# A change to a kernel

A Trainium2 kernel in raw Bass. Each change is traced through the code before it is run; then its result is given, and at the end why.

## The inputs

From the reference program:

~~~python
D_MODEL = 1024
BATCH = 1
SEQ = 1024
DEPTH = 1
DEC_BATCH = 8
DEC_SEQ = 4
PAST_LEN = 2048
PAGE_SIZE = 128
HEAD_DIM = 64
MIX_WIDTH = D_MODEL
DIFF_HEADS = MIX_WIDTH // (4 * HEAD_DIM)
DIFF_WIDTH = DIFF_HEADS * 2 * HEAD_DIM
DIL_WIDTH = MIX_WIDTH - DIFF_WIDTH
DIL_HEADS = DIL_WIDTH // HEAD_DIM
DIL_CONFIGS = ((128, 1), (512, 4), (2048, 16))
MAX_WINDOW = max(w for w, _ in DIL_CONFIGS)
PROJ_WIDTH = 3 * DIFF_WIDTH + 3 * DIL_WIDTH
ROPE_THETA = 10000.0
ATTN_SCALE = HEAD_DIM ** -0.5
Q_BLOCK = 128
N_KEYS = 128
N_EXPERTS = N_KEYS * N_KEYS
PEER_HEADS = 8
PEER_QDIM = 256
PEER_TOPK = 16
PEER_BLOCK = 128
NORM_EPS = 1e-6
SUBLN_EPS = 1e-5
NEG_INF = -1e30
kernel_name = "hymba_diffattn_dilated_peer_adaln_step"
_drawn_inputs = setup_inputs
def setup_inputs(seed: int = 0) -> dict:
    key = jax.random.key(seed)
    ks = jax.random.split(key, 24)
    f32 = jnp.float32
    n_pages = PAST_LEN // PAGE_SIZE
    n_used = DEC_BATCH * n_pages
    n_pool = n_used + max(1, n_used // 4)
    win_buf = min(MAX_WINDOW, PAST_LEN)
    def nrm(k, shape, s=1.0):
        return jax.random.normal(k, shape, f32) * s
    page_table = jax.random.permutation(ks[6], n_pool)[:n_used].reshape(DEC_BATCH, n_pages).astype(jnp.int32)
    return {
        "x_prompt": nrm(ks[0], (BATCH, SEQ, D_MODEL)),
        "x_sample": nrm(ks[1], (DEC_BATCH, DEC_SEQ, D_MODEL)),
        "cache_k_diff": nrm(ks[2], (DEPTH, n_pool, PAGE_SIZE, DIFF_HEADS, 2 * HEAD_DIM)),
        "cache_v_diff": nrm(ks[3], (DEPTH, n_pool, PAGE_SIZE, DIFF_HEADS, 2 * HEAD_DIM)),
        "state_k_win": nrm(ks[4], (DEPTH, DEC_BATCH, win_buf, DIL_HEADS, HEAD_DIM)),
        "state_v_win": nrm(ks[5], (DEPTH, DEC_BATCH, win_buf, DIL_HEADS, HEAD_DIM)),
        "page_table": page_table,
        "c_prompt": nrm(ks[7], (BATCH, D_MODEL)),
        "c_sample": nrm(ks[8], (DEC_BATCH, D_MODEL)),
        "ada_w": nrm(ks[9], (DEPTH, D_MODEL, 6 * D_MODEL), D_MODEL ** -0.5),
        "ada_b": nrm(ks[10], (DEPTH, 6 * D_MODEL), 0.01),
        "norm_attn_g": 1.0 + nrm(ks[11], (DEPTH, D_MODEL), 0.01),
        "norm_ffn_g": 1.0 + nrm(ks[12], (DEPTH, D_MODEL), 0.01),
        "w_in": nrm(ks[13], (DEPTH, D_MODEL, PROJ_WIDTH), D_MODEL ** -0.5),
        "w_o": nrm(ks[14], (DEPTH, MIX_WIDTH, D_MODEL), MIX_WIDTH ** -0.5),
        "diff_lambda": nrm(ks[15], (DEPTH, 4, HEAD_DIM), 0.1),
        "diff_subln_g": 1.0 + nrm(ks[16], (DEPTH, 2 * HEAD_DIM), 0.01),
        "peer_wq": nrm(ks[17], (DEPTH, D_MODEL, PEER_HEADS * PEER_QDIM), D_MODEL ** -0.5),
        "peer_keys": nrm(ks[18], (DEPTH, PEER_HEADS, 2, N_KEYS, PEER_QDIM // 2), (PEER_QDIM // 2) ** -0.5),
        "peer_u": nrm(ks[19], (DEPTH, N_EXPERTS, D_MODEL), D_MODEL ** -0.5),
        "peer_v": nrm(ks[20], (DEPTH, N_EXPERTS, D_MODEL), PEER_HEADS ** -0.5),
        "final_norm_g": 1.0 + nrm(ks[21], (D_MODEL,), 0.01),
    }
def setup_inputs(seed=0):
    import zlib
    import numpy as np
    out = dict(_drawn_inputs(seed))
    spreads = {}
    factors = {'ada_b': 3.217,
     'norm_attn_g': 6.442,
     'norm_ffn_g': 23.991,
     'diff_subln_g': 38.915,
     'final_norm_g': 29.862}
    for name, (base, spread) in spreads.items():
        noise = np.random.default_rng([zlib.crc32(name.encode()), seed]).standard_normal(out[name].shape)
        drawn = base * np.exp(spread * noise) if base else spread * noise
        out[name] = __import__('jax').numpy.asarray(drawn.astype(out[name].dtype))
    for name, factor in factors.items():
        out[name] = (out[name] * factor).astype(out[name].dtype)
    return out
~~~

## The kernel

This version passes the check below. Parts that the changes do not touch are left out, as marked.

~~~python
import math
from contextlib import ExitStack
import concourse.bass as bass
import numpy as np
from concourse import mybir
ACT = mybir.ActivationFunctionType
ALU = mybir.AluOpType
AX = mybir.AxisListType
F32 = mybir.dt.float32
F32R = mybir.dt.float32r
U32 = mybir.dt.uint32
I32 = mybir.dt.int32
ds = bass.ds
P = 128
D = 1024
KC = D // P
TP = 1024
NT = TP // P
NSEQ, SQ = 8, 4
TS = NSEQ * SQ
T = TP + TS
GROUP = 512
PROJ = 6 * GROUP
HD = 64
CH = GROUP // P
PAST = 2048
PAGES = PAST // P
NCOND = 1 + NSEQ
NMOD = 6 * KC
SCALE = HD ** -0.5
# ... lines 31 to 33 left out
NK = 128
PH = 8
TOPK = 16
# ... lines 37 to 40 left out
NBD, WD = 2, DT // 2
GTK = T - DT
GP = NT - ND
STEPS = GP * P + TS
class Steps:
    def __init__(self, nc, name):
        self.sem, self.base, self.n, self.per = nc.alloc_semaphore(name), 0, 0, 0
    def now(self):
        return self.base + self.n
    def turn(self, i, per):
        self.start, self.n, self.per = self.now(), 0, per
        self.base = self.start + i * per
    def turned(self, turns):
        assert self.n == self.per, (self.n, self.per)
        self.base, self.n = self.start + turns * self.per, 0
def step(eng, steps, instruction):
    instruction.then_inc(steps.sem, 1)
    steps.n += 1
    eng.wait_ge(steps.sem, steps.now())
def hold(eng, passed):
    eng.sem_inc(passed, 1)
def host_tables():
# ... lines 63 to 75 left out
    row, part = np.arange(P) % SQ, np.arange(P) // TS
# ... lines 77 to 81 left out
    halves = np.stack([1 - second, second], axis=1).astype(np.float32)
# ... lines 83 to 91 left out
def modulation(nc, io, keep):
    NB = NMOD // CH
    SLOTS = 4
    with ExitStack() as ctx:
        def sb(name, shape, dt=F32):
            return ctx.enter_context(nc.sbuf_tensor(name, shape, dt))
# ... lines 98 to 100 left out
        rows = sb("m_rows", [P, P])
# ... lines 102 to 108 left out
        pT = ctx.enter_context(nc.psum_tensor("m_pT", [P, 512], F32))
        pL = ctx.enter_context(nc.psum_tensor("m_pL", [P, 512], F32))
        pX = ctx.enter_context(nc.psum_tensor("m_pX", [P, 2, 512], F32))
        pM = ctx.enter_context(nc.psum_tensor("m_pM", [P, SLOTS, 512], F32))
# ... lines 113 to 117 left out
        turned = nc.alloc_semaphore("m_turned")
        turned_out = nc.alloc_semaphore("m_turned_out")
# ... lines 120 to 127 left out
        held = nc.alloc_semaphore("m_held")
# ... lines 129 to 131 left out
        with nc.Block() as block:
# ... lines 133 to 167 left out
            def _(pe):
# ... lines 169 to 178 left out
                with pe.Fori(0, NB // SLOTS) as i:
                    for u in range(SLOTS):
                        pe.wait_ge(w_in[u], 16 * i + 16)
                        for k in range(KC):
                            mm = nc.tensor.matmul(pM[0:NCOND, u, :], cT[:, k, :], wada[:, u, k, :],
# ... lines 184 to 188 left out
                        for c in range(CH):
                            tr = nc.tensor.transpose(pX[:, u % 2, c * NCOND:(c + 1) * NCOND],
# ... lines 191 to 229 left out
def project(nc, io, keep):
    ORDER = (2, 5, 0, 1, 3, 4)
    ROPE = (0, 1, 3, 4)
    with ExitStack() as ctx:
        def sb(name, shape, dt=F32):
            return ctx.enter_context(nc.sbuf_tensor(name, shape, dt))
# ... lines 236 to 245 left out
        rows = sb("p_rows", [P, 6, GROUP])
# ... lines 247 to 249 left out
        pj = ctx.enter_context(nc.psum_tensor("p_pj", [P, 6, GROUP], F32))
# ... lines 251 to 257 left out
        turned = nc.alloc_semaphore("p_turned")
# ... lines 259 to 264 left out
        win_out = nc.alloc_semaphore("p_win_out")
# ... lines 266 to 271 left out
        with nc.Block() as block:
            @block.sync
            def _(sp):
# ... lines 275 to 279 left out
                with sp.Fori(0, NT) as i:
                    store(i, P, i * P)
                    for g, name in ks.items():
                        sp.dma_start(flat(name + "_prompt")[ds(i * P, P), :], rows[:, g]).then_inc(stored, 16)
                store(NT, TS, TP)
                sp.dma_start(flat("k_diff_sample"), rows[:TS, 1]).then_inc(stored, 16)
                sp.dma_start(flat("v_diff_sample"), rows[:TS, 2]).then_inc(stored, 16)
                sp.wait_ge(stored, 80 * (NT + 1) + 48)
                for g, name in ((4, "k_win_sample"), (5, "v_win_sample")):
                    sp.dma_start(io[name][0, :, PAST - SQ:PAST].rearrange("b q h e -> b q (h e)"),
                                 io["s_proj"][TP:T, g * GROUP:(g + 1) * GROUP]
# ... lines 291 to 293 left out
            def _(pool):
                pool.dma_start(x[:], xp[0:P, :]).then_inc(x_in, 16)
                pool.dma_start(rope[:, 0], io["t_rope"][0:P, :]).then_inc(rope_in, 16)
                with pool.Fori(1, NT) as i:
                    pool.wait_ge(xn_done, i)
                    pool.dma_start(x[:], xp[ds(i * P, P), :]).then_inc(x_in, 16)
                    pool.wait_ge(rope_rows, 4 * i + 4)
                    pool.dma_start(rope[:, 0], io["t_rope"][ds(i * P, P), :]).then_inc(rope_in, 16)
# ... lines 302 to 304 left out
                pool.dma_start(rope[:TS, 0], io["t_rope"][TP:T, :]).then_inc(rope_in, 16)
            @block.scalar
            def _(act):
                act.sem_inc(v_rows, 2)
                def prepare(i, w):
# ... lines 310 to 314 left out
                    nc.scalar.activation(xn[:w], x[:w], ACT.Copy, scale=rstd[:w]).then_inc(xn_done, 1)
                def tile(i, w, ahead):
                    act.wait_ge(proj_done, 6 * i + 6)
                    for n in range(2):
                        act.wait_ge(turned, 2 * i + n + 1)
                        if w == P:
                            for k in range(4 * n, 4 * n + 4):
                                h = nc.scalar.activation(hT[:, k, :], tp[:, k, :], ACT.Identity,
                                                         bias=keep.mod[:, SHIFT1 * KC + k, 0:1],
# ... lines 324 to 327 left out
                    for n, g in enumerate((2, 5)):
                        act.wait_ge(proj_done, 6 * i + n + 7)
                        act.wait_ge(stored, 80 * i + 80)
                        nc.scalar.activation(rows[:w, g], pj[:w, g], ACT.Copy).then_inc(v_rows, 1)
                prepare(0, P)
                with act.Fori(0, NT - 1) as i:
                    for n in range(WIN_SHARES // (NT - 1)):
                        copy_window(act, io, "k", i * (WIN_SHARES // (NT - 1)) + n).then_inc(win_out, 16)
# ... lines 336 to 338 left out
                act.wait_ge(win_out, 16 * WIN_SHARES)
            @block.tensor
            def _(pe):
                pe.sem_inc(proj_done, 6)
                def turn_rows(i, w):
                    pe.wait_ge(xn_done, i + 1)
                    for k in range(KC):
                        t = nc.tensor.transpose(tp[:, k, :w], xn[:w, k * P:(k + 1) * P], keep.ident[:w, :w])
                        if k % 4 == 3:
                            t.then_inc(turned, 1)
                def tile(i, w, ahead):
                    pe.wait_ge(h_done, 2 * i + 2)
                    for n, g in enumerate(ORDER):
# ... lines 352 to 357 left out
                        for k in range(KC):
                            mm = nc.tensor.matmul(pj[:w, g], hT[:, k, :w], win[:, k, g * GROUP:(g + 1) * GROUP],
                                                  start=(k == 0), stop=(k == KC - 1))
                        mm.then_inc(proj_done, 1)
                turn_rows(0, P)
                with pe.Fori(0, NT - 1) as i:
# ... lines 364 to 367 left out
            def _(v):
                v.sem_inc(rope_rows, 4)
                def norm(i, w):
                    v.wait_ge(squared, i + 1)
                    nc.vector.tensor_scalar(ms[:w], ss[:w], 1.0 / D, EPS, ALU.mult, ALU.add).then_inc(mean_done, 1)
                    v.wait_ge(root_done, i + 1)
                    nc.vector.reciprocal(rstd[:w], rms[:w]).then_inc(rstd_done, 1)
                def rotate(i, w):
                    v.wait_ge(rope_in, 16 * i + 16)
                    v.wait_ge(stored, 80 * i + 80)
                    for n, g in enumerate(ROPE):
                        v.wait_ge(proj_done, 6 * i + 9 + n)
                        src = pj[:w, g].rearrange("p (h t e) -> p h t e", t=2, e=HD // 2)
                        a = tA[:w].rearrange("p (h e) -> p h e", e=HD)
                        b = tB[:w].rearrange("p (h t e) -> p h t e", t=2, e=HD // 2)
                        cos = rope[:w, 0, 0:HD].unsqueeze(1).to_broadcast([w, 8, HD])
                        nsin = rope[:w, 0, HD:HD + 32].unsqueeze(1).to_broadcast([w, 8, HD // 2])
                        sin = rope[:w, 0, HD + 32:2 * HD].unsqueeze(1).to_broadcast([w, 8, HD // 2])
                        nc.vector.tensor_tensor(a, pj[:w, g].rearrange("p (h e) -> p h e", e=HD), cos, ALU.mult)
                        nc.vector.tensor_tensor(b[:, :, 0], src[:, :, 1], nsin, ALU.mult)
                        step(v, dve, nc.vector.tensor_tensor(b[:, :, 1], src[:, :, 0], sin, ALU.mult))
                        nc.vector.tensor_tensor(rows[:w, g], tA[:w], tB[:w], ALU.add).then_inc(rope_rows, 1)
                        v.wait_ge(rope_rows, 4 * i + 5 + n)
                norm(0, P)
                with v.Fori(0, NT - 1) as i:
                    dve.turn(i, 4)
                    norm(i + 1, P)
                    rotate(i, P)
                dve.turned(NT - 1)
                norm(NT, TS)
                rotate(NT - 1, P)
                for n in range(2):
                    v.wait_ge(turned, 2 * NT + n + 1)
                    for k in range(4 * n, 4 * n + 4):
                        hv = hT[:, k, 0:TS].rearrange("p (b q) -> p b q", b=NSEQ)
                        step(v, dve, nc.vector.tensor_tensor(hv, tp[:, k, 0:TS].rearrange("p (b q) -> p b q", b=NSEQ),
                                                             seq_bcast(keep.gs1[:, k, 1:NCOND]), ALU.mult))
                        h = nc.vector.tensor_tensor(hv, hv, seq_bcast(keep.mod[:, SHIFT1 * KC + k, 1:NCOND]), ALU.add)
                    h.then_inc(h_done, 1)
                rotate(NT, TS)
WIN_SHARES = 28
WIN_SHARE = (PAST - SQ) // WIN_SHARES
assert WIN_SHARES * WIN_SHARE == PAST - SQ
def copy_window(eng, io, t, j):
    old = io[f"state_{t}_win"][0].rearrange("b r h e -> b (r h e)")
    new = io[f"{t}_win_sample"][0].rearrange("b r h e -> b (r h e)")
    n = WIN_SHARE * GROUP
# ... lines 415 to 600 stand in the diff
                    for u in range(2):
                        copy_window(pool, io, "v", 2 * i + u).then_inc(win_out[u], 16)
                        pool.wait_ge(win_out[u], 16 * i + 16)
NBK = 3
W = T // NBK
WP = TP - 2 * W
def by_seq(ap):
    return ap.rearrange("p (b q) -> p b q", b=NSEQ)
def sample_attn(nc, io, keep):
    R = 2 * CH * SQ
    NB = P // R
    KEYS = PAST // NB
    PB = KEYS // P
    UNITS = 2 * NSEQ
    SW = KEYS + SQ
    with ExitStack() as ctx:
        def sb(name, shape, dt=F32):
            return ctx.enter_context(nc.sbuf_tensor(name, shape, dt))
        bias = sb("s_bias", [P, 2, SW])
        gsel = sb("s_gsel", [P, R])
        pages = sb("s_pages", [1, NSEQ * PAGES], I32)
        vnew = sb("s_vnew", [SQ, GROUP])
        newT = sb("s_newT", [P, 2, 2 * CH, TS])
        kv = sb("s_kv", [P, 2, PAGES, 2 * GROUP])
        qd = sb("s_qd", [P, 2, CH * (R + 2 * SQ)])
        S = sb("s_S", [P, SW])
        AT = sb("s_AT", [P, PB, P])
# ... lines 628 to 631 left out
        mx = sb("s_mx", [P, UNITS])
        nmx = sb("s_nmx", [P, UNITS])
        sums = sb("s_sums", [P, UNITS])
# ... lines 635 to 638 left out
        pS = ctx.enter_context(nc.psum_tensor("s_pS", [P, 2 * 512], F32))
        pT = ctx.enter_context(nc.psum_tensor("s_pT", [P, PB, P], F32))
        pO = ctx.enter_context(nc.psum_tensor("s_pO", [P, 2, GROUP], F32))
        pA = ctx.enter_context(nc.psum_tensor("s_pA", [P, 512], F32))
        NEW = KEYS
# ... lines 644 to 651 left out
        scored = nc.alloc_semaphore("s_scored")
        max_done = nc.alloc_semaphore("s_max_done")
        exp_done = nc.alloc_semaphore("s_exp_done")
        probs_turned = nc.alloc_semaphore("s_probs_turned")
        probs_out = nc.alloc_semaphore("s_probs_out")
        mixed = nc.alloc_semaphore("s_mixed")
        mixed_out = nc.alloc_semaphore("s_mixed_out")
# ... lines 659 to 667 left out
        with nc.Block() as block:
            @block.sync
            def _(sp):
                sp.dma_start(pages[:], io["page_table"].rearrange("b g -> (b g)").unsqueeze(0)).then_inc(small_in, 16)
                sp.dma_start(bias[:], io["t_sample_bias"]).then_inc(small_in, 16)
                sp.dma_start(gsel[:], io["t_gsel"]).then_inc(small_in, 16)
                sp.dma_start(new, io["s_proj"][TP:T, :]).then_inc(small_in, 16)
                sp.wait_ge(small_in, 64)
                for b in range(NSEQ):
                    if b:
                        sp.wait_ge(mixed, 2 * b - 1)
                    for p in range(PAGES):
                        page = sp.value_load(pages[0:1, b * PAGES + p:b * PAGES + p + 1], min_val=0, max_val=NPOOL - 1)
                        sp.dma_start(kv[:, 0, p], io["kv_pages"][ds(page, 1)].rearrange("a p n -> (a p) n")
                                     ).then_inc(kv_in[0], 16)
                    if b:
                        sp.wait_ge(mixed, 2 * b)
# ... lines 685 to 688 left out
            def _(pool):
                nc.gpsimd.memset(qd[:], 0.0).then_inc(zeroed, 1)
                for b in range(NSEQ):
                    for g in range(2):
                        if b or g:
                            pool.wait_ge(mixed, 2 * b + g)
                        pool.dma_start(vnew[:], io["s_proj"][TP + SQ * b:TP + SQ * (b + 1), (2 + 3 * g) * GROUP:
                                                             (3 + 3 * g) * GROUP]).then_inc(vnew_in, 16)
            @block.tensor
            def _(pe):
                pe.wait_ge(small_in, 64)
                for t in range(2):
                    for c in range(2 * CH):
                        g, n = c // CH, c % CH
                        col = (3 * g + t) * GROUP + n * P
                        tr = nc.tensor.transpose(pA[:, (t * 2 * CH + c) * TS:(t * 2 * CH + c + 1) * TS],
                                                 new[:, col:col + P], keep.ident[0:TS, 0:TS])
                tr.then_inc(new_turned, 1)
# ... lines 707 to 709 left out
                def unit(b, g):
# ... lines 711 to 713 left out
                    for c in range(CH):
                        for n in range(NB):
                            nc.tensor.matmul(pS[R * n:R * n + R, 0:KEYS], qd[:, g, c * R:(c + 1) * R],
                                             kv[:, g, PB * n:PB * (n + 1), c * P:(c + 1) * P], start=(c == 0),
                                             stop=(c == CH - 1), skip_group_check=True)
                    for c in range(CH):
                        mm = nc.tensor.matmul(pS[R * (NB - 1):P, NEW:NEW + SQ], qd[:, g, c * R:(c + 1) * R],
                                              newT[:, 1, CH * g + c, SQ * b:SQ * (b + 1)], start=(c == 0), stop=(c == CH - 1),
                                              skip_group_check=True)
                    mm.then_inc(scored, 1)
                    pe.wait_ge(exp_done, u + 1)
                    for q in range(PB):
                        nc.tensor.transpose(pT[:, q], S[:, q * P:(q + 1) * P], keep.ident[:])
                    nc.tensor.transpose(pS[0:SQ, TURNED:TURNED + R], S[R * (NB - 1):P, NEW:NEW + SQ],
                                        keep.ident[R * (NB - 1):P, R * (NB - 1):P]).then_inc(probs_turned, 1)
                    pe.wait_ge(probs_out, 2 * u + 2)
                    if u >= 2:
                        pe.wait_ge(mixed_out, u - 1)
# ... lines 732 to 737 left out
                    nc.tensor.matmul(pO[R * (NB - 1):P, g], ATn[:], vnew[:], start=False, stop=True,
                                     skip_group_check=True).then_inc(mixed, 1)
# ... lines 740 to 749 left out
                for b in range(NSEQ):
                    for g in range(2):
                        u = 2 * b + g
                        for c in range(CH):
                            head = O[u][:, c * P:(c + 1) * P]
                            if g == 0:
                                at = (c * NSEQ + b) * SQ
                                for s in range(2):
                                    mm = nc.tensor.matmul(pS[:, at:at + SQ], head,
                                                          selw[:, u, (2 * c + s) * SQ:(2 * c + s + 1) * SQ],
                                                          start=(s == 0), stop=(s == 1))
                            else:
                                at = 512 + (c * NSEQ + b) * 2 * SQ
                                mm = nc.tensor.matmul(pS[:, at:at + 2 * SQ], head, selw[:, u, 2 * c * SQ:2 * (c + 1) * SQ],
# ... lines 764 to 766 left out
            def _(v):
# ... lines 768 to 817 left out
                for s in range(2):
                    rows = slice(HD * s, HD * s + HD)
# ... lines 820 to 833 left out
def mix_out(nc, io, keep):
    with ExitStack() as ctx:
        def sb(name, shape, dt=F32):
            return ctx.enter_context(nc.sbuf_tensor(name, shape, dt))
        XS = 5
# ... lines 839 to 845 left out
        ps = ctx.enter_context(nc.psum_tensor("o_ps", [P, 6, 512], F32))
        pt = ctx.enter_context(nc.psum_tensor("o_pt", [P, KC, P], F32))
# ... lines 848 to 856 left out
        mixed = nc.alloc_semaphore("o_mixed")
# ... lines 858 to 873 left out
        with nc.Block() as block:
# ... lines 875 to 894 left out
            def _(act):
# ... lines 896 to 913 left out
                for k in range(KC):
# ... lines 915 to 918 left out
                    cols = slice(k * P, (k + 1) * P)
# ... lines 920 to 922 left out
            def _(pe):
                for c in range(CH):
                    pe.wait_ge(squared, c + 1)
                    for b in range(NBK):
                        mm = nc.tensor.matmul(ps[:, b, 0:W], keep.ones[:], sq[:, 0, b * W:(b + 1) * W],
# ... lines 928 to 1029 left out
def peer_scores(nc, io, keep):
    with ExitStack() as ctx:
        def sb(name, shape, dt=F32):
            return ctx.enter_context(nc.sbuf_tensor(name, shape, dt))
# ... lines 1034 to 1039 left out
        S = sb("q_S", [P, 2, NT + 1, NK])
        pq = ctx.enter_context(nc.psum_tensor("q_pq", [P, NBK, 512], F32))
        pk = ctx.enter_context(nc.psum_tensor("q_pk", [P, 512], F32))
        pS = ctx.enter_context(nc.psum_tensor("q_pS", [P, NBK, 4, NK], F32))
# ... lines 1044 to 1051 left out
        scored = nc.alloc_semaphore("q_scored")
        s_out = nc.alloc_semaphore("q_s_out")
        held = nc.alloc_semaphore("q_held")
# ... lines 1055 to 1057 left out
        def each(eng, body):
            with eng.Fori(0, NHC // 2) as i:
                for u in range(2):
                    body(i, u, 2 * i + u)
# ... lines 1062 to 1068 left out
                def turn(i, u, c, more):
                    if more:
                        sp.wait_ge(lo_done, c + 1)
                        sp.dma_start(wq[:, u], wview[:, :, ds((c + 2) * P, P)]).then_inc(wq_in[u], 16)
                        sp.wait_ge(keys_turned, c + 1)
                        sp.dma_start(keys[:, u], kview[ds(c + 2, 1)].rearrange("a n d -> (a n) d")).then_inc(keys_in[u], 16)
                    sp.wait_ge(s_out, c + 2)
                    sp.dma_start(io["s_s"][0:TP, ds(c, 1), :].rearrange("(i p) a n -> p i (a n)", p=P),
                                 S[:, u, 0:NT]).then_inc(stored[u], 16)
                    sp.dma_start(io["s_s"][TP:T, ds(c, 1), :].rearrange("p a n -> p (a n)"),
                                 S[0:TS, u, NT]).then_inc(stored[u], 16)
# ... lines 1080 to 1099 left out
                def turn(i, u, c):
                    pe.wait_ge(keys_in[u], 16 * i + 16)
                    pe.wait_ge(keys_out, c + 1)
                    nc.tensor.transpose(pk[:, 0:P], keys[:, u, :], keep.ident[:]).then_inc(keys_turned, 1)
                    pe.wait_ge(lo_done, c + 1)
                    pe.wait_ge(q_out, c + 1)
                    for b in range(NBD):
                        cols = slice(b * WD, (b + 1) * WD)
                        for k in range(KC):
                            split_product(nc, pq[:, b, 0:WD], wh[:, u, k, :], wl[:, u, k, :], keep.hi_d[:, k, cols],
                                          keep.lo_d[:, k, cols], k == 0, k == KC - 1)
                    for k in range(KC):
                        mm = split_product(nc, pq[:, NBD, 0:GTK], wh[:, u, k, :], wl[:, u, k, :], keep.hi_g[:, k],
                                           keep.lo_g[:, k], k == 0, k == KC - 1)
                    mm.then_inc(queried, 1)
                    pe.wait_ge(keys_out, c + 2)
                    pe.wait_ge(q_out, c + 2)
                    pe.wait_ge(s_out, c + 1)
                    for i in range(NT + 1):
                        w = P if i < NT else TS
                        mm = nc.tensor.matmul(pS[0:w, i // 4, i % 4, :], qT[:, u, i * P:i * P + w], keysT[:, u, :],
                                              start=True, stop=True)
                    mm.then_inc(scored, 1)
# ... lines 1123 to 1126 left out
                def turn(i, u, c):
                    act.wait_ge(queried, c + 3)
                    nc.scalar.activation(qT[:, u, 0:DT].rearrange("p (b w) -> p b w", b=NBD), pq[:, 0:NBD, 0:WD], ACT.Copy)
                    nc.scalar.activation(qT[:, u, DT:T], pq[:, NBD, 0:GTK], ACT.Copy).then_inc(q_out, 1)
# ... lines 1131 to 1135 left out
                def turn(i, u, c):
                    v.wait_ge(keys_turned, c + 1)
                    nc.vector.tensor_copy(keysT[:, u, :], pk[:, 0:P]).then_inc(keys_out, 1)
                    v.wait_ge(scored, c + 1)
                    v.wait_ge(stored[u], 32 * i + 32)
                    nc.vector.tensor_copy(S[:, u, 0:NT].rearrange("p (b i) n -> p b i n", b=2), pS[:, 0:2])
                    nc.vector.tensor_copy(S[0:TS, u, NT], pS[0:TS, 2, 0]).then_inc(s_out, 1)
                each(v, turn)
def peer_route(nc, io, keep):
# ... lines 1145 to 1150 left out
    with ExitStack() as ctx:
        def sb(name, shape, dt=F32):
            return ctx.enter_context(nc.sbuf_tensor(name, shape, dt))
# ... lines 1154 to 1158 left out
        sums = sb("r_sums", [P, PH, TOPK * TOPK])
        best = sb("r_best", [P, PH, TOPK])
        place = sb("r_place", [P, PH, TOPK], U32)
        part = sb("r_part", [P, 4, PH * TOPK], U32)
# ... lines 1163 to 1179 left out
        exp_done = nc.alloc_semaphore("r_exp_done")
# ... lines 1181 to 1192 left out
        held = nc.alloc_semaphore("r_held")
# ... lines 1194 to 1198 left out
        def halves(eng, w, body):
            for h in range(2 if w == P else 1):
                n = NGT // 2 if w == P else w // GT
                with eng.Fori(0, n // SLOTS) as r:
                    body(h, n // SLOTS * h + r, SLOTS * r)
        def each(eng, body):
            with eng.Fori(0, ND) as i:
                body(i, P)
# ... lines 1207 to 1387 left out
                def exps(i, w):
                    act.wait_ge(shifted, i + 1)
                    nc.scalar.activation(pick[0:w, 2], pick[0:w, 2], ACT.Exp).then_inc(exp_done, 1)
# ... lines 1391 to 1435 left out
                    def turn(h, q, r):
                        g = SLOTS * q
                        pool.wait_ge(hot2_done, NGT * i + g + 1)
                        hold(pool, pool_held)
                        nc.gpsimd.tensor_copy(second[:].rearrange("p s t -> p (s t)"),
                                              pickT[:, 1, ds(GT * g, GT * SLOTS)]).then_inc(second_done, 1)
                        pool.wait_ge(second_done, NGT // SLOTS * i + q + 1)
                        hold(pool, pool_held)
                        for u in range(SLOTS):
                            pool.wait_ge(spread, NGT * i + g + u + 1)
                            hold(pool, pool_held)
                            for t in range(GT - 1):
                                x = nc.gpsimd.tensor_scalar(hot2[:, u, t], keep.iota[:], second[:, u, t:t + 1], None,
                                                            ALU.is_equal)
                            x.then_inc(hot2_done, 1)
# ... lines 1451 to 1460 left out
                    def turn(h, q, r):
                        g = SLOTS * q
                        for u in range(SLOTS):
                            pe.wait_ge(hot1_done, NGT * i + g + u + 1)
                            pe.wait_ge(hot2_done, NGT * i + g + u + 2)
                            pe.wait_ge(last_done, NGT * i + g + u + SLOTS + 1)
                            pe.wait_ge(g_out, NGT * i + g + u + 1)
                            for t in range(GT):
                                x = nc.tensor.matmul(pG[:, u, t], hot2[:, u, t], hot1[:, u, t], start=True, stop=True)
                            x.then_inc(spread, 1)
# ... lines 1471 to 1479 left out
        def sb(name, shape, dt=F32):
            return ctx.enter_context(nc.sbuf_tensor(name, shape, dt))
        uu = sb("e_u", [P, 2, KC, P])
        vv = sb("e_v", [P, 2, D])
# ... lines 1484 to 1503 left out
        v_in = [nc.alloc_semaphore(f"e_v_in{u}") for u in range(2)]
# ... lines 1505 to 1525 left out
        held = nc.alloc_semaphore("e_held")
# ... lines 1527 to 1761 left out
        def sb(name, shape, dt=F32):
            return ctx.enter_context(nc.sbuf_tensor(name, shape, dt))
# ... lines 1764 to 1768 left out
        rows = sb("f_rows", [P, GP + 1, D])
# ... lines 1770 to 1782 left out
        turned = nc.alloc_semaphore("f_turned")
# ... lines 1784 to 1878 left out
    def turned(k):
        n = k.shape[:-3]
        k = k.reshape(n + (P, CH, P))
        return np.moveaxis(k, -3, -1).swapaxes(-3, -2).reshape(n + (P, GROUP))
# ... lines 1883 to 1890 left out
    before = nc.snapshot_sems()
# ... lines 1892 to 1895 left out
    keep = Keep()
    with ExitStack() as ctx:
        def sb(name, shape, dt=F32):
            return ctx.enter_context(nc.sbuf_tensor(name, shape, dt))
        keep.ident = sb("k_ident", [P, P])
        keep.ones = sb("k_ones", [P, P])
        keep.iota = sb("k_iota", [P, NK])
        keep.param = sb("k_param", [P, NMOD + 3 * KC + 1])
        keep.mod = sb("k_mod", [P, NMOD, NCOND])
        keep.gs1 = sb("k_gs1", [P, KC, NCOND])
        keep.gs2 = sb("k_gs2", [P, KC, NCOND])
        keep.neglam = sb("k_neglam", [P, 1])
        keep.halves = sb("k_halves", [P, 2])
        keep.sign = sb("k_sign", [P, 2])
# ... lines 1910 to 1912 left out
        keep.OT = sb("k_OT", [P, KC, T])
# ... lines 1914 to 1916 left out
        keep.acc = room[:, 0:KC * DT].rearrange("p (k t) -> p k t", k=KC)
        keep.rest = room[:, KC * DT:KC * T]
        keep.hi_d = sb("k_hi_d", [P, KC, DT], F32R)
        keep.lo_d = sb("k_lo_d", [P, KC, DT], F32R)
        keep.g_idx = sb("k_g_idx", [P, STEPS], I32)
        keep.g_w = sb("k_g_w", [P, STEPS])
# ... lines 1923 to 1959 left out
~~~

## The check

Each version is built for the chip and then run in the instruction-level simulator with its race detector on. The run must end, and the outputs must be finite and agree with the reference within bounds. A version can fail by a data race, a semaphore race, a deadlock, NaN or inf, wrong values, a read of memory that it has not written, or a refusal by the build. The simulator fills memory that was never written with NaN and refuses most reads of bytes that still belong to an earlier tile.

## Change 1, to the kernel above

~~~diff
--- before.py
+++ after.py
@@ -415,186 +415,211 @@
     return eng.dma_start(new[:, ds(j * n, n)], old[:, ds(j * n + SQ * GROUP, n)])
 def prompt_attn(nc, io, keep):
     NB = NT
+    CHUNKS = 2 * CH
+    TILES = CHUNKS * NB
+    LEAD = 3
+    BANKS = 3
     with ExitStack() as ctx:
         def sb(name, shape, dt=F32):
             return ctx.enter_context(nc.sbuf_tensor(name, shape, dt))
         bias = sb("a_bias", [P, 2, TP])
         qk = sb("a_qk", [P, 2, 2, NB, P])
         vv = sb("a_vv", [P, 2, NB, P])
-        qkT = sb("a_qkT", [P, 2, TP])
-        S = sb("a_S", [P, 2, 2, TP])
-        A = sb("a_A", [P, 2, TP])
-        AT = sb("a_AT", [P, NB, P])
-        mx = sb("a_mx", [P, 2, 2])
-        nmx = sb("a_nmx", [P, 2, 2])
-        sums = sb("a_sums", [P, 2, 2])
-        rs = sb("a_rs", [P, 2, 2])
+        qkT = sb("a_qkT", [P, 2, 2, TP])
+        S = sb("a_S", [P, LEAD, 2, TP])
+        A = sb("a_A", [P, 2, 2, TP])
+        AT = sb("a_AT", [P, 2, 2, NB, P])
+        mx = sb("a_mx", [P, LEAD, 2])
+        nmx = sb("a_nmx", [P, LEAD, 2])
+        sums = sb("a_sums", [P, LEAD, 2])
+        rs = sb("a_rs", [P, LEAD, 2])
         pS = ctx.enter_context(nc.psum_tensor("a_pS", [P, 2, TP], F32))
-        pT = ctx.enter_context(nc.psum_tensor("a_pT", [P, NB, P], F32))
-        pO = ctx.enter_context(nc.psum_tensor("a_pO", [P, 2, 512], F32))
+        pT = ctx.enter_context(nc.psum_tensor("a_pT", [P, BANKS, 4, P], F32))
+        pO = ctx.enter_context(nc.psum_tensor("a_pO", [P, 4, P], F32))
         bias_in = nc.alloc_semaphore("a_bias_in")
         qk_in = [nc.alloc_semaphore(f"a_qk_in{u}") for u in range(2)]
         v_in = [nc.alloc_semaphore(f"a_v_in{u}") for u in range(2)]
         turned = nc.alloc_semaphore("a_turned")
-        turned_out = nc.alloc_semaphore("a_turned_out")
+        evicted = nc.alloc_semaphore("a_evicted")
         scored = nc.alloc_semaphore("a_scored")
         max_done = nc.alloc_semaphore("a_max_done")
         exp_done = nc.alloc_semaphore("a_exp_done")
         probs = nc.alloc_semaphore("a_probs")
-        probs_turned = nc.alloc_semaphore("a_probs_turned")
-        probs_out = nc.alloc_semaphore("a_probs_out")
         mixed = nc.alloc_semaphore("a_mixed")
         mixed_out = nc.alloc_semaphore("a_mixed_out")
+        win_out = [nc.alloc_semaphore(f"a_win_out{u}") for u in range(2)]
         dve = Steps(nc, "a_dve")
-        win_out = [nc.alloc_semaphore(f"a_win_out{u}") for u in range(2)]
-        held = nc.alloc_semaphore("a_held")
-        NCH = D // P
         view = io["s_proj"][0:TP, :].rearrange("(i p) (g n) -> p i g n", p=P, g=6)
-        def units(g):
-            return 1 + g
-        def each(eng, body, turn=None):
-            for g in range(2):
-                with eng.Fori(0, CH // 2) as i:
-                    if turn:
-                        turn(g, i)
-                    for u in range(2):
-                        c = 2 * i + u
-                        body(g, u, c, 2 * g + i, CH * g + c, NB * CH * g + c * (NB * units(g)))
-                if turn:
-                    turn(g, None)
+        def units(j):
+            return 1 + j // CH
+        def halves(i):
+            return [range(0, min(4, i + 1))] + ([range(4, i + 1)] if i >= 4 else [])
+        fill_qk, fill_probs, fills = {}, {}, 0
+        for n in range(4):
+            fill_qk[0, n], fills = fills, fills + 1
+        for t in range(-1, TILES - 1):
+            for s in range(units((t + 1) // NB)):
+                for h in range(len(halves((t + 1) % NB))):
+                    fill_probs[t + 1, s, h], fills = fills, fills + 1
+            if t >= 0 and 1 <= t % NB <= 4 and t // NB + 1 < CHUNKS:
+                fill_qk[t // NB + 1, t % NB - 1], fills = fills, fills + 1
+        units_before = [sum(units(x // NB) for x in range(t)) for t in range(TILES + 1)]
         with nc.Block() as block:
             @block.sync
             def _(sp):
                 sp.dma_start(bias[:], io["t_prompt_bias"]).then_inc(bias_in, 16)
-                def load(g, u, c, r, j, m0):
-                    sp.wait_ge(turned, 4 * j + 4)
+                for j in range(CHUNKS):
+                    g, c, u = j // CH, j % CH, j % 2
+                    cols = slice(c * P, (c + 1) * P)
+                    if j >= 2:
+                        sp.wait_ge(turned, fill_qk[j - 2, 3] + 1)
                     for t in range(2):
-                        sp.dma_start(qk[:, u, t], view[:, :, 3 * g + t, ds(c * P, P)]).then_inc(qk_in[u], 16)
-                    sp.wait_ge(mixed_out, NB * j + 2)
-                    sp.dma_start(vv[:, u], view[:, :, 3 * g + 2, ds(c * P, P)]).then_inc(v_in[u], 16)
-                each(sp, load)
+                        sp.dma_start(qk[:, u, t], view[:, :, 3 * g + t, cols]).then_inc(qk_in[u], 16)
+                    if j >= 2:
+                        sp.wait_ge(mixed, NB * (j - 1))
+                    sp.dma_start(vv[:, u], view[:, :, 3 * g + 2, cols]).then_inc(v_in[u], 16)
             @block.tensor
             def _(pe):
-                pe.sem_inc(turned, 8)
-                pe.sem_inc(probs_turned, 1)
-                def scores(i, j):
+                def free(fill):
+                    if fill >= BANKS:
+                        pe.wait_ge(evicted, fill - BANKS + 1)
+                def turn_qk(j, n):
+                    if n == 0:
+                        pe.wait_ge(qk_in[j % 2], 32 * (j // 2) + 32)
+                    fill = fill_qk[j, n]
+                    free(fill)
+                    for k in range(4):
+                        tr = nc.tensor.transpose(pT[:, fill % BANKS, k], qk[:, j % 2, n // 2, 4 * (n % 2) + k], keep.ident[:])
+                    tr.then_inc(turned, 1)
+                def scores(t):
+                    j, i = t // NB, t % NB
                     w = (i + 1) * P
-                    for s in range(2):
-                        pe.wait_ge(max_done, 2 * NB * j + 2 * i + s + 1)
-                        for c0 in range(0, w, 512):
-                            c1 = min(w, c0 + 512)
-                            mm = nc.tensor.matmul(pS[:, s, c0:c1], qkT[HD * s:HD * s + HD, 0, i * P:(i + 1) * P],
-                                                  qkT[HD * s:HD * s + HD, 1, c0:c1], start=True, stop=True)
-                        mm.then_inc(scored, 1)
-                def chunk(g, u, c, r, j, m0):
-                    pe.wait_ge(qk_in[u], 32 * r + 32)
-                    for n in range(4):
-                        if n >= 2:
-                            pe.wait_ge(turned_out, 4 * j + n - 1)
-                        for k in range(4 * (n % 2), 4 * (n % 2) + 4):
-                            tr = nc.tensor.transpose(pT[:, k, :], qk[:, u, n // 2, k, :], keep.ident[:])
-                        tr.then_inc(turned, 1)
-                    pe.wait_ge(turned_out, 4 * j + 4)
-                    scores(0, j)
-                    scores(1, j)
-                    pe.wait_ge(v_in[u], 16 * r + 16)
-                    for i in range(NB):
-                        for s in range(units(g)):
-                            m = m0 + i * units(g) + s
-                            pe.wait_ge(probs, m + 1)
-                            pe.wait_ge(probs_out, m + 1)
-                            for k in range(i + 1):
-                                tr = nc.tensor.transpose(pT[:, k, :], A[:, s, k * P:(k + 1) * P], keep.ident[:])
-                            tr.then_inc(probs_turned, 1)
-                            if i + 2 < NB and s == 0:
-                                scores(i + 2, j)
-                            pe.wait_ge(probs_out, m + 2)
-                            pe.wait_ge(mixed_out, NB * j + i + 9)
-                            for k in range(i + 1):
-                                mm = nc.tensor.matmul(pO[:, i % 2, s * P:(s + 1) * P], vv[:, u, k, :], AT[:, k, :],
-                                                      start=(k == 0), stop=(k == i))
-                            mm.then_inc(mixed, 1)
-                each(pe, chunk)
+                    if i == 0:
+                        pe.wait_ge(evicted, fill_qk[j, 3] + 1)
+                    if t:
+                        pe.wait_ge(max_done, 2 * t)
+                    for c0 in range(0, w, 512):
+                        c1 = min(w, c0 + 512)
+                        for s in range(2):
+                            rows = slice(HD * s, HD * s + HD)
+                            mm = nc.tensor.matmul(pS[:, s, c0:c1], qkT[rows, j % 2, 0, i * P:(i + 1) * P],
+                                                  qkT[rows, j % 2, 1, c0:c1], start=True, stop=True)
+                    mm.then_inc(scored, 1)
+                def turn_probs(t):
+                    for s in range(units(t // NB)):
+                        pe.wait_ge(probs, units_before[t] + s + 1)
+                        for h, part in enumerate(halves(t % NB)):
+                            fill = fill_probs[t, s, h]
+                            free(fill)
+                            for k in part:
+                                tr = nc.tensor.transpose(pT[:, fill % BANKS, k % 4], A[:, t % 2, s, k * P:(k + 1) * P],
+                                                         keep.ident[:])
+                            tr.then_inc(turned, 1)
+                def mix(t):
+                    j, i = t // NB, t % NB
+                    if i == 0:
+                        pe.wait_ge(v_in[j % 2], 16 * (j // 2) + 16)
+                    pe.wait_ge(evicted, fill_probs[t, units(j) - 1, len(halves(i)) - 1] + 1)
+                    if t >= 2:
+                        pe.wait_ge(mixed_out, t - 1)
+                    for k in range(i + 1):
+                        if units(j) == 1:
+                            mm = nc.tensor.matmul(pO[:, t % 2], vv[:, j % 2, k], AT[:, t % 2, 0, k], start=(k == 0),
+                                                  stop=(k == i))
+                        else:
+                            for s in range(2):
+                                rows = slice(HD * s, HD * s + HD)
+                                mm = nc.tensor.matmul(pO[rows, t % 2], vv[:, j % 2, k, rows], AT[:, t % 2, s, k],
+                                                      start=(k == 0), stop=(k == i), skip_group_check=True)
+                    mm.then_inc(mixed, 1)
+                for n in range(4):
+                    turn_qk(0, n)
+                for t in range(LEAD):
+                    scores(t)
+                turn_probs(0)
+                for t in range(TILES):
+                    if t + LEAD < TILES:
+                        scores(t + LEAD)
+                    if t + 1 < TILES:
+                        turn_probs(t + 1)
+                    mix(t)
+                    if 1 <= t % NB <= 4 and t // NB + 1 < CHUNKS:
+                        turn_qk(t // NB + 1, t % NB - 1)
             @block.vector
             def _(v):
-                v.sem_inc(max_done, 2)
-                v.sem_inc(mixed_out, 10)
                 v.wait_ge(bias_in, 16)
-                def maxima(i, g, j):
-                    w, e = (i + 1) * P, i % 2
+                def maxima(t):
+                    j, i = t // NB, t % NB
+                    w, e = (i + 1) * P, t % LEAD
+                    v.wait_ge(scored, t + 1)
                     for s in range(2):
-                        v.wait_ge(scored, 2 * NB * j + 2 * i + s + 1)
-                        hold(v, held)
                         step(v, dve, nc.vector.tensor_tensor_reduce(
-                            S[:, e, s, 0:w], pS[:, s, 0:w], bias[:, g, TP - w:TP], SCALE, -3e38,
+                            S[:, e, s, 0:w], pS[:, s, 0:w], bias[:, j // CH, TP - w:TP], SCALE, -3e38,
                             ALU.add, ALU.max, mx[:, e, s:s + 1]))
                         nc.vector.tensor_scalar(nmx[:, e, s:s + 1], mx[:, e, s:s + 1], -1.0, None,
                                                 ALU.mult).then_inc(max_done, 1)
-                def combine(i, g, j, m0):
-                    w, e = (i + 1) * P, i % 2
-                    for s in range(2):
-                        v.wait_ge(exp_done, 2 * NB * j + 2 * i + s + 1)
-                        step(v, dve, nc.vector.reciprocal(rs[:, e, s:s + 1], sums[:, e, s:s + 1]))
-                    if g == 0:
-                        step(v, dve, nc.vector.tensor_scalar(rs[:, e, 1:2], rs[:, e, 1:2], keep.neglam[:, 0:1],
-                                                             None, ALU.mult))
-                        v.wait_ge(probs_turned, m0 + i + 1)
-                        step(v, dve, nc.vector.tensor_scalar(A[:, 0, 0:w], S[:, e, 0, 0:w], rs[:, e, 0:1], None,
+                def combine(t):
+                    j, i = t // NB, t % NB
+                    w, e = (i + 1) * P, t % LEAD
+                    v.wait_ge(exp_done, 2 * t + 2)
+                    step(v, dve, nc.vector.reciprocal(rs[:, e], sums[:, e]))
+                    if t >= 2:
+                        v.wait_ge(turned, fill_probs[t - 2, units((t - 2) // NB) - 1, len(halves((t - 2) % NB)) - 1] + 1)
+                    if units(j) == 1:
+                        nc.vector.tensor_scalar(rs[:, e, 1:2], rs[:, e, 1:2], keep.neglam[:, 0:1], None, ALU.mult)
+                        step(v, dve, nc.vector.tensor_scalar(A[:, t % 2, 0, 0:w], S[:, e, 0, 0:w], rs[:, e, 0:1], None,
                                                              ALU.mult))
-                        nc.vector.scalar_tensor_tensor(out=A[:, 0, 0:w], in0=S[:, e, 1, 0:w],
-                                                       scalar=rs[:, e, 1:2], in1=A[:, 0, 0:w], op0=ALU.mult,
+                        nc.vector.scalar_tensor_tensor(out=A[:, t % 2, 0, 0:w], in0=S[:, e, 1, 0:w],
+                                                       scalar=rs[:, e, 1:2], in1=A[:, t % 2, 0, 0:w], op0=ALU.mult,
                                                        op1=ALU.add).then_inc(probs, 1)
                     else:
                         for s in range(2):
-                            v.wait_ge(probs_turned, m0 + 2 * i + (s if i else 1))
-                            nc.vector.tensor_scalar(A[:, s, 0:w], S[:, e, s, 0:w], rs[:, e, s:s + 1], None,
+                            nc.vector.tensor_scalar(A[:, t % 2, s, 0:w], S[:, e, s, 0:w], rs[:, e, s:s + 1], None,
                                                     ALU.mult).then_inc(probs, 1)
-                def chunk(g, u, c, r, j, m0):
-                    for n in range(4):
-                        v.wait_ge(turned, 4 * j + n + 9)
-                        b = 4 * (n % 2)
-                        nc.vector.tensor_copy(qkT[:, n // 2, b * P:(b + 4) * P],
-                                              pT[:, b:b + 4, :].rearrange("p k q -> p (k q)")).then_inc(turned_out, 1)
-                    maxima(0, g, j)
-                    maxima(1, g, j)
-                    combine(0, g, j, m0)
-                    for i in range(NB):
-                        if i + 1 < NB:
-                            combine(i + 1, g, j, m0)
-                        if i + 2 < NB:
-                            maxima(i + 2, g, j)
-                        v.wait_ge(mixed, m0 + (i + 1) * units(g))
-                        dst, e = keep.OT[:, ds(j, 1), i * P:(i + 1) * P], i % 2
-                        if g == 0:
-                            nc.vector.tensor_copy(dst, pO[:, e, 0:P].unsqueeze(1)).then_inc(mixed_out, 1)
-                        else:
-                            nc.vector.tensor_copy(dst[0:HD], pO[0:HD, e, 0:P].unsqueeze(1))
-                            nc.vector.tensor_copy(dst[HD:P], pO[HD:P, e, P:2 * P].unsqueeze(1)).then_inc(mixed_out, 1)
-                def turn(g, i):
-                    if i is None:
-                        dve.turned(CH // 2)
-                    else:
-                        dve.turn(i, 2 * NB * (6 - 2 * g))
-                each(v, chunk, turn)
+                for t in range(LEAD):
+                    maxima(t)
+                combine(0)
+                for t in range(TILES):
+                    if t + 1 < TILES:
+                        combine(t + 1)
+                    if t + LEAD < TILES:
+                        maxima(t + LEAD)
+                    v.wait_ge(mixed, t + 1)
+                    j, i = t // NB, t % NB
+                    nc.vector.tensor_copy(keep.OT[:, j, i * P:(i + 1) * P], pO[:, t % 2]).then_inc(mixed_out, 1)
             @block.scalar
             def _(act):
-                act.sem_inc(probs_out, 1)
-                def exps(i, j):
-                    w, e = (i + 1) * P, i % 2
+                def keep_qk(j, n):
+                    fill = fill_qk[j, n]
+                    act.wait_ge(turned, fill + 1)
+                    b = 4 * (n % 2)
+                    nc.scalar.activation(qkT[:, j % 2, n // 2, b * P:(b + 4) * P],
+                                         pT[:, fill % BANKS].rearrange("p k q -> p (k q)"), ACT.Copy).then_inc(evicted, 1)
+                def keep_probs(t):
+                    for s in range(units(t // NB)):
+                        for h, part in enumerate(halves(t % NB)):
+                            fill = fill_probs[t, s, h]
+                            act.wait_ge(turned, fill + 1)
+                            nc.scalar.activation(AT[:, t % 2, s, part.start:part.stop], pT[:, fill % BANKS, 0:len(part)],
+                                                 ACT.Copy).then_inc(evicted, 1)
+                def exps(t):
+                    w, e = (t % NB + 1) * P, t % LEAD
                     for s in range(2):
-                        act.wait_ge(max_done, 2 * NB * j + 2 * i + s + 3)
+                        act.wait_ge(max_done, 2 * t + s + 1)
                         nc.scalar.activation(S[:, e, s, 0:w], S[:, e, s, 0:w], ACT.Exp, bias=nmx[:, e, s:s + 1],
                                              accum_out=sums[:, e, s:s + 1]).then_inc(exp_done, 1)
-                def chunk(g, u, c, r, j, m0):
-                    exps(0, j)
-                    exps(1, j)
-                    for i in range(NB):
-                        for s in range(units(g)):
-                            act.wait_ge(probs_turned, m0 + i * units(g) + s + 2)
-                            nc.scalar.activation(AT[:, 0:i + 1, :], pT[:, 0:i + 1, :], ACT.Copy).then_inc(probs_out, 1)
-                        if i + 2 < NB:
-                            exps(i + 2, j)
-                each(act, chunk)
+                for n in range(4):
+                    keep_qk(0, n)
+                for t in range(LEAD):
+                    exps(t)
+                keep_probs(0)
+                for t in range(TILES):
+                    if t + 1 < TILES:
+                        keep_probs(t + 1)
+                    if t + LEAD < TILES:
+                        exps(t + LEAD)
+                    if 1 <= t % NB <= 4 and t // NB + 1 < CHUNKS:
+                        keep_qk(t // NB + 1, t % NB - 1)
             @block.gpsimd
             def _(pool):
                 with pool.Fori(0, WIN_SHARES // 2) as i:
~~~

### Trace

1. Hunks in diff order.
 - Constants: CHUNKS = 8, TILES = 64, LEAD = 3, BANKS = 3.
 - SBUF: `qkT`, `A` and `AT` gain slots; `S`, `mx`, `nmx`, `sums` and `rs` go to three slots.
 - PSUM: `pT` becomes `[P, BANKS, 4, P]` and `pO` becomes `[P, 4, P]`; `pS` is unchanged.
 - Semaphores: `evicted` replaces `turned_out`, `probs_turned` and `probs_out`; `held` and all starting credits go.
 - Fill tables `fill_qk`, `fill_probs`, `units_before`; all loops are unrolled.
 - sync: loads keyed on `turned` and `mixed`.
 - tensor: `turn_qk`, `scores`, `turn_probs`, `mix`.
 - vector: `maxima`, `combine`, copy of `pO`.
 - scalar: `keep_qk`, `keep_probs`, `exps`.

2. PSUM space. `pS` is 2*1024*4 = 8192 B, four banks. `pT` is 3*4*128*4 = 6144 B, three banks, one per fill. `pO` is 4*128*4 = 2048 B, one bank. The sum is 16384 B, exactly eight banks. It fits, but the slots `pO[:, 0]` and `pO[:, 1]` now lie in one bank; before, `[P, 2, 512]` gave each its own. Step 9 returns to this.

3. SBUF. The large tensors are 8192 + 16384 + 8192 + 16384 + 24576 + 16384 + 16384 = 106496 B. `sample_attn` holds `kv` alone at 131072 B beside the same kept tensors it shares with this phase, and it builds. What `room` is, and whether `hi_d` is allocated before the two phases, is left out, but they cannot raise this phase above that one if they are live in both. Space closes.

4. Does the fill numbering match both engines? The tensor queue runs `turn_qk(0, 0..3)` (fills 0-3), `turn_probs(0)` (fill 4), then in trip t `turn_probs(t+1)` followed by `turn_qk` when `1 <= t % NB <= 4`. The table loop from t = -1 numbers them in that order. The scalar queue evicts in the same order: `keep_qk(0, n)`, `keep_probs(0)`, `keep_probs(t+1)`, `keep_qk`. Fill 3 reuses bank 0 and waits `evicted >= 1`; fill 4 waits 2. Writer and reader of `pT` sit in different banks at all times. Closed by `pe.wait_ge(evicted, fill - BANKS + 1)`.

5. Can the engines block each other without the credits? Start: `scores(0)` waits `evicted >= 4`; `scores(1)` waits `max_done >= 2`, `scores(2)` waits 4. `exps(0)` needs `max_done >= 1`; `combine(0)` needs `exp_done >= 2`; `turn_probs(0)` needs `probs >= 1`. Trip 0: `scores(3)` needs 6, which maxima 0-2 supply; `maxima(3)` needs `scored >= 4`; `exps(3)` needs 7 and 8.
 Middle: trip 5 issues `scores(8)`, waiting for `fill_qk[1,3]`, which was turned in trip 4 and evicted in the scalar queue's trip 4 after `exps(7)`. `exps(7)` needs only `maxima(7)` of vector trip 4, before that trip's wait on `mixed`.
 Last: trip 63 needs only fills of tile 63. No cycle. Sync waits `mixed >= 8` for chunk 2's V, and chunk 2's Q/K is needed first at trip 9. Closed.

6. Slot reuse in SBUF. `maxima(3)` overwrites `S[:, 0]` after `combine(0)` on the same queue, with the `step` waits of `combine(1)` between them, and `combine(0)` waited for both exps. `exps(3)` writes `sums[:, 0]` after `max_done` of tile 3, so after `combine(0)`. `combine(2)` writes `A[:, 0]` after `turned` of tile 0's last fill. `AT[:, t % 2]` is rewritten after `turned` of tile t, issued behind `mix(t-2)`; the Trainium skill's TensorE page says matmuls complete in program order. `qkT` slot (j+1)%2 is rewritten after transposes issued behind all scores of chunk j-1. Each closes.

7. Vector dependences. `tensor_scalar(rs[:, e, 1:2] ...)` has no wait of its own, but the next instruction carries `step`, and the later reader of `rs[:, e, 1:2]` comes after that wait; the queue is strict FIFO. `nmx` reads `mx` after `step`. `hold` before `tensor_tensor_reduce` is gone; `scored >= t + 1` still precedes it, and what `hold` is for beyond an increment is not printed. Without a rule against it, no fault is established there.

8. Operands and flags. Group 1 writes `pO[rows, t % 2]`, 64-row halves at partitions 0 and 64, from `vv` columns of the same half. Each half's `start` clears only its own two quadrants, so the interleaved sums survive. A `start` also clears bits for the neighbouring slot, but that slot's group is complete. In `scores`, the two row halves of `qkT` write `pS[:, 0]` and `pS[:, 1]`, distinct banks. The `ACT.Copy` of `pT[:, bank, 0:len(part)]` matches `AT[..., start:stop]` in shape. Values close.

9. Can `mix(t)` write `pO`'s bank while VectorE copies slot (t-1)%2 out of it? The direct wait is `pe.wait_ge(mixed_out, t - 1)`, which covers copies 0 to t-2 only; that sufficed when slots were separate banks. An indirect order exists: tensor trip t runs `turn_probs(t + 1)` before `mix(t)`, waiting for `probs` of `combine(t + 1)`, which stands in vector trip t, behind the copy of tile t-1. With t = 10, `combine(11)` follows the copy of tile 9 on the FIFO, so `mix(10)` is ordered behind it. This holds for t up to 62.

10. The last trip lacks that link. At t = 63, `if t + 1 < TILES` is false, so `turn_probs(64)` is absent, and `scores(66)` too. `mix(63)` waits `evicted` for tile 63's last fill and `mixed_out >= 62`, meaning copies 0 to 61. Tile 63's probabilities come from `combine(63)` in vector trip 62, ahead of the copy of tile 62. Nothing orders that copy before `mix(63)`.
 Timing favours overlap: `mix(62)` ends and raises `mixed` to 63, which releases the copy of `pO[:, 0]`; `mix(63)` is next on the tensor queue, and its fills were transposed before `mix(62)`. Its 16 matmuls write `pO[:, 1]` over both partition halves, the same bank and quadrants. The Trainium skill's PSUM page says a TensorE write and a VectorE read of one bank and quadrant collide even at disjoint columns, with no arbitration.

11. Weighing. Bytes, counts, slots and queue order otherwise agree, and no deadlock was found. The only fault found is the unordered access to the single `pO` bank between the copy of tile 62 and `mix(63)`. It touches disjoint bytes, so it counts only if bank sharing is judged, as the check's mention of races and the chip's rule suggest. The forecast is a PSUM bank conflict at the final tile, with a real chance of passing if only bytes are compared.

Verdict before the run: it fails with a data race (chance of passing: 42 in 100).

### Result

The version failed with a data race.

~~~text
PsumBankConflict: PSUM bank conflict (core 0): DVE READ(a_pO) and the earlier PE WRITE(a_pO) both use PSUM bank 7, partitions 0-31, and nothing orders them: the earlier instruction is PE instruction #1837 and engine DVE is only synchronized with PE instructions through #1826.
Prior Instruction I-2737 :  PE Matmult out=[dt.float32@a_pO_set+128:[[512, 64], [1, 128]]] in=[dt.float32@a_AT_set+2688:[[4096, 128], [1, 128]], dt.float32@a_vv_set+1664:[[2048, 128], [1, 64]]] start_tensor_calc=False stop_tensor_calc=False tile_size=(128, 64) tile_position=(0, 0) 
Current Instruction I-3765 : DVE TensorCopy wait:S[a_mixed]>=63 out=[dt.float32@k_OT_set+8160:[[8448, 128], [1, 128]]] in=[dt.float32@a_pO_set:[[512, 128], [1, 128]]]  update:S[a_mixed_out]++1
~~~

## Trying a fix

Step 10 found it: `S[a_mixed]>=63` marks the copy of tile 62, and PE #1837, writing `a_pO_set+128`, belongs to `mix(63)`, both in bank 7. The wait `mixed_out >= t - 1` leaves out copy t-1; the repair must count it.

~~~diff
--- before.py
+++ after.py
@@ -521,6 +521,6 @@
                         pe.wait_ge(v_in[j % 2], 16 * (j // 2) + 16)
                     pe.wait_ge(evicted, fill_probs[t, units(j) - 1, len(halves(i)) - 1] + 1)
-                    if t >= 2:
-                        pe.wait_ge(mixed_out, t - 1)
+                    if t:
+                        pe.wait_ge(mixed_out, t)
                     for k in range(i + 1):
                         if units(j) == 1:
~~~

`mix(63)` now waits for 63 increments of `mixed_out`, so the copy of tile 62 ends before the shared bank is written. That copy needs only `mixed >= 63`, raised by `mix(62)`, so no cycle forms; up to tile 62 the order already held through `probs`. No space or count changes. The remaining risk is a fault in the later phases or in the values, which the stop hid. Chance of passing: 92 in 100.

The patched version passed the check.

The run confirms that waiting for copy t-1 removes the conflict and that no other fault follows in the check; the patched version was not run on a chip. The patch cures the fault. It gives up only the overlap of the copy of tile 62 with `mix(63)`, since earlier tiles were already so ordered. One bank per slot of `pO`, as before the change, would be another place to mend, paid for with a bank of `pT`.

## Why change 1 failed

The deciding rule is the one the message states: a DVE read and a PE write in one bank and partition range, with nothing ordering them, conflict. The Trainium skill's PSUM page agrees, disjoint columns included. Before the change `pO` was `[P, 2, 512]`, so each slot had its own bank and the two-tile distance of the wait sufficed.

By the PSUM page a chip is harmed too when the accesses overlap: `PSUM_COLLISION` and wrong data; not run.

The trace in hindsight. Step 10 decided it, with step 9 showing why only the last tile is exposed. Three slips changed nothing in the verdict. In step 1, "all loops are unrolled" is false, since `with pool.Fori(0, WIN_SHARES // 2) as i:` remains. Also in step 1, `evicted` does not replace `probs_turned`: the waits on it became waits on `turned`. In step 5, "trip 63 needs only fills of tile 63" leaves out the wait for `mixed_out >= 62`, which step 10 gives; vector trip 61 supplies it, so there is still no cycle. The doubt in step 11, whether disjoint bytes in one bank count, is settled: they do. Step 3 rested partly on left-out lines, and step 7 left the removed `hold` open; the patched version drops it as well and passed the simulator.

To carry over. When a change packs two alternating PSUM slots into one bank, on the same 32-partition quadrants, check that the writer of one slot is ordered behind the reader of the other on every trip, the last included, where a lookahead step that supplied the order indirectly is skipped.
